# A change to a kernel

A Trainium2 kernel in raw Bass. Each change is traced through the code before it is run; then its result is given, and at the end why.

## The inputs

From the reference program:

~~~python
D_MODEL = 2048
BATCH = 1
SEQ = 256
DEPTH = 1
MIX_WIDTH = D_MODEL
ATT_HEADS = 8
ATT_HEAD_DIM = (MIX_WIDTH // 2) // ATT_HEADS
ATT_WIDTH = ATT_HEADS * ATT_HEAD_DIM
DILATED_CONFIGS = ((128, 1), (512, 4), (2048, 16))
RET_HEADS = 8
RET_V_DIM = (MIX_WIDTH - ATT_WIDTH) // RET_HEADS
RET_K_DIM = RET_V_DIM // 2
RET_QK_WIDTH = RET_HEADS * RET_K_DIM
RET_WIDTH = RET_HEADS * RET_V_DIM
RET_CHUNK = 128
IN_WIDTHS = (ATT_WIDTH, ATT_WIDTH, ATT_WIDTH, RET_QK_WIDTH, RET_QK_WIDTH, RET_WIDTH, RET_WIDTH)
IN_WIDTH = sum(IN_WIDTHS)
IN_SPLITS = tuple(int(i) for i in np.cumsum(IN_WIDTHS)[:-1])
D_FF = ((8 * D_MODEL // 3 + 255) // 256) * 256
N_ADA = 9
EPS = 1e-6
kernel_name = 'hybrid_dilated_attn_retention_macaron_adaln'
_drawn_inputs = setup_inputs
def setup_inputs(seed: int = 0) -> dict:
    key = jax.random.key(seed)
    ks = jax.random.split(key, 16)
    D = D_MODEL
    f32 = jnp.float32
    def nrm(k, shape, scale):
        return jax.random.normal(k, shape, f32) * scale
    def gain(k):
        return 1.0 + 0.01 * jax.random.normal(k, (DEPTH, D), f32)
    return {
        'x': jax.random.normal(ks[0], (BATCH, SEQ, D), f32),
        'c': jax.random.normal(ks[1], (BATCH, D), f32),
        'w_ada': nrm(ks[2], (DEPTH, D, N_ADA * D), 0.5 * D ** -0.5),
        'b_ada': nrm(ks[3], (DEPTH, N_ADA * D), 0.01),
        'g_ffn1': gain(ks[4]),
        'w1_gate': nrm(ks[5], (DEPTH, D, D_FF), D ** -0.5),
        'w1_up': nrm(ks[6], (DEPTH, D, D_FF), D ** -0.5),
        'w1_down': nrm(ks[7], (DEPTH, D_FF, D), D_FF ** -0.5),
        'g_mix': gain(ks[8]),
        'w_in': nrm(ks[9], (DEPTH, D, IN_WIDTH), D ** -0.5),
        'w_out': nrm(ks[10], (DEPTH, MIX_WIDTH, D), MIX_WIDTH ** -0.5),
        'g_ffn2': gain(ks[11]),
        'w2_gate': nrm(ks[12], (DEPTH, D, D_FF), D ** -0.5),
        'w2_up': nrm(ks[13], (DEPTH, D, D_FF), D ** -0.5),
        'w2_down': nrm(ks[14], (DEPTH, D_FF, D), D_FF ** -0.5),
        'g_final': 1.0 + 0.01 * jax.random.normal(ks[15], (D,), f32),
    }
def setup_inputs(seed=0):
    import zlib
    import numpy as np
    out = dict(_drawn_inputs(seed))
    spreads = {}
    factors = {'b_ada': 5.944, 'g_ffn1': 8.0, 'g_mix': 8.0, 'g_ffn2': 8.0, 'g_final': 5.49}
    for name, (base, spread) in spreads.items():
        noise = np.random.default_rng([zlib.crc32(name.encode()), seed]).standard_normal(out[name].shape)
        drawn = base * np.exp(spread * noise) if base else spread * noise
        out[name] = __import__('jax').numpy.asarray(drawn.astype(out[name].dtype))
    for name, factor in factors.items():
        out[name] = (out[name] * factor).astype(out[name].dtype)
    return out
~~~

## The kernel

This version passes the check below. Parts that the changes do not touch are left out, as marked.

~~~python
from contextlib import ExitStack
import numpy as np
import concourse.bass as bass
import concourse.mybir as mybir
F32 = mybir.dt.float32
F32R = mybir.dt.float32r
BF16 = mybir.dt.bfloat16
ALU = mybir.AluOpType
ACT = mybir.ActivationFunctionType
AX = mybir.AxisListType
P = 128
T = 256
D = 2048
DT = D // P
FF = 5632
GW = 512
NT = GW // P
KC = 2
CH = KC * GW
RING = 4
HEADS = 8
DK = 64
MIX_IN = 6144
# ... lines 24 to 28 left out
FA = 6
EARLY = 4
LATE = 2
SLICES = DT // KC
FIRST = 4
PART = 4
GATES = (2, 5, 8)
AQ, AK, AV, RQ, RK, RV, RG = 0, 8, 16, 24, 28, 32, 40
class Group:
    def __init__(self, kind, n, side, chunks, ahead=None, tile0=0, column=0):
        self.kind, self.n, self.side, self.chunks, self.count = kind, n, side, list(chunks), len(chunks)
        self.first, self.last = self.chunks[0], self.chunks[-1]
        self.ahead, self.tile0, self.column = ahead, tile0, column
GATE, UP, DOWN, IN, OUT = "gate", "up", "down", "in", "out"
def plan():
    groups, held, at = [], {}, 0
    numbers = {GATE: 0, UP: 0, DOWN: 0, IN: 0, OUT: 0}
    def add(kind, side, count, first, tile0=0, column=0, chunks=None):
# ... lines 47 to 53 left out
    at = 2 * FIRST * SLICES
# ... lines 55 to 57 left out
    for f in range(2):
        for first, bodies in ((FIRST if f == 0 else 0, FA), (FA, BODIES)):
# ... lines 60 to 63 left out
            tiles = (bodies - (0 if bodies == FA else FA)) * NT
# ... lines 65 to 67 left out
        if f == 0:
# ... lines 69 to 73 left out
            for q in range(4):
                add(OUT, q % 2, SLICES, at, column=q)
                at += SLICES
            marks["ffn2"] = at
    marks["end"] = at
    return groups, marks
GROUPS, MARKS = plan()
WHOLE, PARTED, LATER = GROUPS[:FIRST], GROUPS[FIRST:2 * FIRST], GROUPS[2 * FIRST:]
OPEN_END = 2 * FIRST * SLICES
ADA_FROM = FIRST * (PART + SLICES) - RING
# ... lines 84 to 90 stand in the diff
ADA_ORDER = ([16 * v + k for s in range(SLICES) for v in (1, 0) for k in (2 * s, 2 * s + 1)]
             + [16 * v + k for v in (2, 4, 3, 5, 7, 6, 8) for k in range(DT)])
ADA_PACE = ((ADA_FROM, 0), (MARKS["in"] - 8, 82), (MARKS["in"] + 6, 82), (MARKS["in"] + 33, 91),
            (MARKS["out"], 91), (MARKS["out"] + 20, 96), (MARKS["ffn2"] + 10, 96), (MARKS["ffn2"] + 78, 112))
def ada_chunks():
    at = []
    for (c0, n0), (c1, n1) in zip(ADA_PACE, ADA_PACE[1:]):
        at += [c0 + (c1 - c0) * (i + 1) // (n1 - n0) - 1 for i in range(n1 - n0)]
    return at
ADA_AT = ada_chunks()
ADA_EARLY = SLICES * 4
def vector_done(v):
    return ADA_AT[max(i for i, m in enumerate(ADA_ORDER) if m // DT == v) - ADA_EARLY]
def schedule():
    table = {}
    def put(chunk, *stages):
        table.setdefault(chunk, []).extend(stages)
    def boundary(n, res):
        c0 = NORM_AT[n] - TAIL + 1
        put(c0 - 10, ("warm_root", n))
# ... lines 111 to 128 stand in the diff
        put(vector_done(v) + 1, ("gate_col", layer))
    for n in (1, 2):
        put(NORM_AT[n] - 4, ("mod_scale", n))
    res = 0
    for g in GROUPS:
        e = g.last
        if g.kind == GATE:
# ... lines 136 to 166 left out
    for i, c in enumerate(ROT_AT):
# ... lines 168 to 170 left out
    for h in range(HEADS):
        put(RET_FROM + 2 * h, ("ret_scores", h))
        put(RET_FROM + 2 * h + 1, ("ret_out", h))
        put(RET_FROM + 2 * h + 2, ("stats", h))
# ... lines 175 to 181 stand in the diff
        put(RET_FROM + 20 + p, ("split_ret", p))
    for h in range(4, 8):
# ... lines 184 to 191 stand in the diff
    extra = {NORM_AT[n] + 1 + i: RING + i for n in (1, 2) for i in range(2)}
    slot, before, user, turn = [], [], {}, 0
    for c in range(CHUNKS):
        if c in extra:
            at = extra[c]
        else:
            at, turn = turn % RING, turn + 1
        slot.append(at)
        before.append(user.get(at))
        user[at] = c
# ... lines 202 to 208 stand in the diff
        i = 4 * s
        order += [("ada", i), ("ada", i + 1), ("ada", i + 2), ("w", i), ("w", i + 1), ("ada", i + 3), ("scale", s),
                  ("w", i + 2), ("low", s), ("w", i + 3)]
    i, start, end = 4 * PART, FIRST * PART, ADA_FROM
    pending = None
    for c in range(start, end):
        order.append(("w", c))
# ... lines 216 to 230 left out
def tables():
# ... lines 232 to 234 left out
    at = np.arange(T, dtype=np.float32).reshape(2, P).T[:, :, None]
# ... lines 236 to 239 left out
    count = sum(((dist >= 0) & (dist <= window) & (dist % dilation == 0)).astype(float)
# ... lines 241 to 246 left out
    return np.concatenate([part[n] for n, _ in TABLE], 1).astype(np.float32)
def build(nc, x_in, c_in, w_ada, b_ada, gains_in, g_final, w_all, table_in_hbm, out_t):
    with ExitStack() as ctx:
        def sb(name, shape, dt=F32):
            return ctx.enter_context(nc.sbuf_tensor(name, shape, dt))
# ... lines 252 to 262 stand in the diff
        s3 = sb("scratch3", [P, 2 * GW])
        tab = sb("table", [P, table_in_hbm.shape[1]])
        ada = sb("ada", [P, 9 * DT])
        gain = sb("gains", [P, 3, DT])
        scl = sb("mod_scale", [P, DT])
        c_col = sb("cond_col", [P, DT])
        c_row = sb("cond_row", [P, D])
        gate_row = sb("gate_row", [P, D])
        gate_col = sb("gate_col", [P, DT])
        ssq = sb("sum_squares", [P, 2, 4])
        total = sb("total_squares", [P, 2])
        part = sb("part_mean", [P, 2])
        warm = sb("warm", [P, 4])
        root = sb("root", [P, 2])
        rinv = sb("inverse_root", [P, 2])
        var = sb("var", [P, 3, 2 * HEADS])
        mv = sb("mean_var", [P, 2 * HEADS, 2])
        stats = sb("stats", [P, 2, 6])
        mx = sb("score_max", [P, 2, 2])
# ... lines 282 to 300 stand in the diff
            tb[name] = tab[:, at:at + n]
            at += n
        ident, eps, cos, sin = tb["ident"], tb["eps"], tb["cos"], tb["sin"]
        mask, count = tb["mask"], tb["count"]
        junk = s0[:, :].bitcast(BF16)
# ... lines 306 to 309 left out
        c_turned = sem("c_turned")
# ... lines 311 to 314 left out
        x_in_sem = [sem(f"x_in{t}") for t in range(2)]
        raw_in = [sem(f"raw_in{i}") for i in range(RING)]
        early_in = [sem(f"early_in{i}") for i in range(EARLY)]
        ada_in = [sem(f"ada_in{i}") for i in range(LATE)]
        c_ready = sem("c_ready")
# ... lines 320 to 328 left out
        hid_turned = sem("hid_turned")
        hid_hi = sem("hid_hi")
        hid_ready = sem("hid_ready")
        in_kept = sem("in_kept")
# ... lines 333 to 339 stand in the diff
        mod_hi = sem("mod_hi")
        gained = sem("gained")
        root_ready = sem("root_ready")
        scl_ready = sem("scl_ready")
        xn_ready = sem("xn_ready")
        xt_done = sem("xt_done")
        xt_kept = sem("xt_kept")
        mod_f32 = sem("mod_f32")
        mod_ready = sem("mod_ready")
# ... lines 349 to 385 left out
        def aside(g):
            at = (g.n - PARTED[0].n) * 2 * GW
# ... lines 388 to 395 left out
        def both(buf):
            return buf.rearrange("p (b n) -> p b n", b=2)
        def scaled(q):
            return (s1, s2)[q % 2]
# ... lines 400 to 411 stand in the diff
            hi, lo = (AQ + k, AK + k) if k < HEADS else (RV + k - HEADS, RG + k - HEADS)
            return proj_r[:, hi, :], proj_r[:, lo, :]
        def y_pair(p):
            return proj_r[:, RV + 2 * p:RV + 2 * p + 2, :], proj_r[:, RG + 2 * p:RG + 2 * p + 2, :]
# ... lines 416 to 425 left out
        def _(sp):
            def w_chunk(c):
                if c >= RING:
                    sp.wait_ge(lo_ready, c - RING + 1)
                sp.dma_start(raw[:, c % RING, :], w_all[c]).then_inc(raw_in[c % RING], 16)
            def early_tile(i):
                if i >= EARLY:
                    sp.wait_ge(ada_step, i - EARLY + 1)
                sp.dma_start(ada_early[:, i % EARLY, :], w_ada[i]).then_inc(early_in[i % EARLY], 16)
            def late_tile(i):
                if i - ADA_EARLY >= LATE:
                    sp.wait_ge(ada_step, i - LATE + 1)
                sp.dma_start(araw[:, i % LATE, :], w_ada[i]).then_inc(ada_in[i % LATE], 16)
            def gate_store(layer):
                sp.wait_ge(gate_ready, layer + 1)
                sp.dma_start(gate_hbm[layer].rearrange("(p j) -> p j", j=DT), gate_col[:, :]).then_inc(gate_out, 16)
            def gate_load(layer):
                sp.wait_ge(gate_out, 16 * layer + 16)
                if layer == 0:
                    sp.wait_ge(hid_turned, FIRST)
                else:
                    sp.wait_ge(res_free, (8, 12)[layer - 1])
# ... lines 448 to 458 stand in the diff
            for kind, n in OPENING:
                if kind == "ada" and n >= EARLY:
                    early_tile(n)
                elif kind == "w" and n >= RING:
                    w_chunk(n)
            late = {}
            for i in range(len(ADA_AT) - LATE):
                at = ADA_AT[i] + 8
                for n in (1, 2):
                    if ADA_AT[i] < NORM_AT[n] < ADA_AT[i + LATE]:
                        at = NORM_AT[n] + 12
# ... lines 470 to 475 left out
            for c in range(ADA_FROM, CHUNKS):
                w_chunk(c)
                for i in late.get(c, ()):
                    if c - 12 in (NORM_AT[1], NORM_AT[2]):
                        sp.wait_ge(w_free, c - 12 + 3)
# ... lines 481 to 485 left out
                if c == OPEN_END + 16:
                    sp.wait_ge(hid_f32, FIRST)
                    sp.dma_start(tab[:, EARLY_COLS:], table_in_hbm[:, EARLY_COLS:]).then_inc(table_in, 16)
                if c == CHUNKS - 60:
                    sp.wait_ge(ada_step, 9 * DT)
                    sp.dma_start(c_row[:, :], g_final.to_broadcast([P, D])).then_inc(final_in, 16)
            half = 2 * GW
            for t in range(2):
                sp.wait_ge(out_act, t + 1)
                sp.dma_start(out_t[:, t, 0:half], xs[:, t, 0:half]).then_inc(out_stored, 16)
                sp.wait_ge(out_dve, t + 1)
                sp.dma_start(out_t[:, t, half:], xs[:, t, half:]).then_inc(out_stored, 16)
            sp.wait_ge(out_stored, 64)
        @block.scalar
        def _(act):
            def w_hi(c):
                act.wait_ge(raw_in[c % RING], 16 * (c // RING + 1))
                if BEFORE[c] is not None:
                    act.wait_ge(w_free, BEFORE[c] + 1)
                if SLOT[c] >= RING:
                    act.wait_ge(ada_step, ada_done(c))
                nc.scalar.copy(w_parts(c)[0], raw[:, c % RING, :]).then_inc(hi_ready, 1)
            def set_group_aside(g):
                act.wait_ge(w_free, g.chunks[PART - 1] + 1)
                nc.scalar.copy(both(aside(g)), ps[:, 2 * g.side:2 * g.side + 2, :]).then_inc(set_aside, 1)
            def silu(b):
# ... lines 512 to 516 left out
                act.wait_ge(w_free, g.last + 1)
                if b >= FIRST:
                    act.wait_ge(hid_turned, b - 1)
                nc.scalar.activation(both(hid_buf(b)[:, :]), ps[:, 2 * g.side:2 * g.side + 2, :], ACT.Silu).then_inc(silu_ready, 1)
            def hid_high(b):
                act.wait_ge(hid_turned, b + 1)
                nc.scalar.copy(hid[:, hid_tiles(b), 0:T], by_tile(hid_bank(b), NT)).then_inc(hid_hi, 1)
            def in_keep(i):
                g = IN_GROUPS[i]
                act.wait_ge(w_free, g.last + 1)
                for t in range(2):
                    ins = nc.scalar.copy(proj[:, g.tile0:g.tile0 + NT, t * P:t * P + P],
                                         ps[:, 2 * g.side + t, :].rearrange("p (n i) -> p n i", i=P))
# ... lines 530 to 536 stand in the diff
                                               accum_out=ssq[:, t, q:q + 1])
                ins.then_inc(sq_ready, 1)
            def tail_squares(m):
                n, t = m // 2, m % 2
                act.wait_ge(res_step, 2 * (RES_AT[n] + 3) + t + 1)
                nc.scalar.activation(s2[:, t * GW:t * GW + GW], xs[:, t, 3 * GW:], ACT.Square,
                                     accum_out=ssq[:, t, 3:4]).then_inc(sq_ready, 1)
            def warm_root(n):
                nc.scalar.activation(warm[:, n:n + 1], eps[:, 0:1], ACT.Sqrt)
# ... lines 546 to 552 stand in the diff
                if q >= 2:
                    act.wait_ge(xt_done, 2 * (q - 2) + 2)
                for t in range(2):
                    ins = nc.scalar.activation(xn_buf(t, q), xs[:, t, GW * q:GW * q + GW], ACT.Copy, scale=rinv[:, t:t + 1])
                ins.then_inc(xn_ready, 1)
            def keep_x(j):
                act.wait_ge(xt_done, j + 1)
                nc.scalar.copy(xnt[:, 2 * j:2 * j + 2, :], by_tile(j, 2)).then_inc(xt_kept, 1)
            def modulate_first(j):
                act.wait_ge(const_in, 32)
                act.wait_ge(scl_ready, j + 1)
                act.wait_ge(xt_kept, j + 1)
                if j >= 2:
                    act.wait_ge(mod_ready, j - 1)
                for t, k in enumerate((2 * j, 2 * j + 1)):
                    ins = nc.scalar.activation(plain(j)[:, t * T:t * T + T], xnt[:, k, :], ACT.Identity, scale=scl[:, k:k + 1],
                                               bias=ada[:, k:k + 1])
                ins.then_inc(mod_f32, 1)
# ... lines 571 to 583 stand in the diff
                act.wait_ge(rinv_ready, 6 + t)
                act.wait_ge(gained, 2)
                nc.scalar.activation(xs[:, t, 0:2 * GW], xs[:, t, 0:2 * GW], ACT.Copy, scale=rinv[:, t:t + 1]).then_inc(out_act, 1)
            def keep_qk(n):
                act.wait_ge(qk_turned, n + 1)
                nc.scalar.copy(turned_pair(n), ps[:, 7, :].rearrange("p (n t) -> p n t", t=T)).then_inc(qk_kept, 1)
# ... lines 590 to 594 left out
            def keep_p(h):
# ... lines 596 to 598 left out
                nc.scalar.copy(att_buf(s1, h), ps[:, 5, 0:3 * P]).then_inc(pt_kept, 1)
            def att_hi(h):
                act.wait_ge(ao_done, h + 1)
                nc.scalar.copy(y_split(h)[0], ps[:, 6, 0:T]).then_inc(y_hi, 1)
            def keep_o(h):
                act.wait_ge(ro_done, h + 1)
                nc.scalar.copy(proj[:, RV + h, :], ps[:, 5, 0:T]).then_inc(ro_kept, 1)
            def std(half):
                act.wait_ge(var_ready, half + 1)
                c = slice(HEADS * half, HEADS * half + HEADS)
                nc.scalar.activation(var[:, 2, c], var[:, 1, c], ACT.Sqrt).then_inc(std_ready, 1)
            def silu_g(half):
                act.wait_ge(in_kept, len(IN_GROUPS) - 1 + half)
                g = proj[:, RG + 4 * half:RG + 4 * half + 4, :]
                nc.scalar.activation(g, g, ACT.Silu).then_inc(g_silu, 1)
            def ret_hi(p):
                act.wait_ge(y_turned, p + 1)
                nc.scalar.copy(y_pair(p)[0], by_tile(y_bank(p), 2)).then_inc(y_hi, 1)
            stage = {"silu": silu, "turn_hid": hid_high, "in_keep": in_keep, "squares": squares, "root": take_root,
                     "tail_squares": tail_squares, "warm_root": warm_root, "final": final, "mod": modulate, "turn_qk": keep_qk, "exp": exp, "turn_p": keep_p, "split_att": att_hi,
                     "ret_out": keep_o, "std": std, "silu_g": silu_g, "split_ret": ret_hi}
            act.wait_ge(c_in_sem, 16)
# ... lines 621 to 651 stand in the diff
                if kind == "scale" and n > 0:
                    pending = n
                elif kind == "w" and n >= FIRST:
                    w_hi(n)
                    if pending is not None:
                        modulate_first(pending)
# ... lines 658 to 667 left out
        def _(dve):
# ... lines 669 to 673 left out
            def w_lo(c):
                dve.wait_ge(hi_ready, c + 1)
                hi, lo = w_parts(c)
                nc.vector.tensor_tensor(lo, raw[:, c % RING, :], hi.bitcast(F32), ALU.subtract).then_inc(lo_ready, 1)
            def ada_tile(i):
                if i < ADA_EARLY:
                    dve.wait_ge(early_in[i % EARLY], 16 * (i // EARLY + 1))
                    src = ada_early[:, i % EARLY, :]
                else:
                    dve.wait_ge(ada_in[i % LATE], 16 * ((i - ADA_EARLY) // LATE + 1))
# ... lines 684 to 687 left out
                nc.vector.tensor_tensor_reduce(junk, src, c_row[:, :], 1.0, ada[:, m:m + 1], ALU.mult, ALU.add,
                                               ada[:, m:m + 1]).then_inc(ada_step, 1)
            def set_gate(layer):
                v = GATES[layer]
                dve.wait_ge(ada_step, max(i for i, m in enumerate(ADA_ORDER) if m // DT == v) + 1)
                if layer > 0:
                    dve.wait_ge(gate_out, 16 * layer)
                nc.vector.tensor_scalar(gate_col[:, :], ada[:, v * DT:v * DT + DT], (0.5, 1.0, 0.5)[layer], None,
                                        ALU.mult).then_inc(gate_ready, 1)
            def mod_scale(n, tiles=slice(0, DT), done=None):
                v = 3 * n + 1
                dve.wait_ge(ada_step, max(i for i, m in enumerate(ADA_ORDER) if m // DT in (v, v - 1)) + 1 if n else done)
                nc.vector.scalar_tensor_tensor(out=scl[:, tiles], in0=ada[:, v * DT + tiles.start:v * DT + tiles.stop], scalar=1.0,
                                               in1=gain[:, n, tiles], op0=ALU.add, op1=ALU.mult).then_inc(scl_ready, 1)
            def gate_sum(b):
                g = group(GATE, b)
                dve.wait_ge(w_free, g.last + 1)
                nc.vector.tensor_tensor(both(aside(g)), ps[:, 2 * g.side:2 * g.side + 2, :], both(aside(g)),
                                        ALU.add).then_inc(gate_summed, 1)
            def product(b):
                g, gate = group(UP, b), hid_source(b)
                dve.wait_ge(w_free, g.last + 1)
# ... lines 710 to 714 left out
                nc.vector.tensor_tensor(both(gate), both(gate), up, ALU.mult).then_inc(hid_f32, 1)
            def hid_low(b):
                dve.wait_ge(hid_hi, b + 1)
                tiles = hid_tiles(b)
                nc.vector.tensor_tensor(hid[:, tiles, T:2 * T], by_tile(hid_bank(b), NT), hid[:, tiles, 0:T].bitcast(F32),
                                        ALU.subtract).then_inc(hid_ready, 1)
            def residual(r):
                g = RES_GROUPS[r]
                cols = slice(GW * g.column, GW * g.column + GW)
                dve.wait_ge(w_free, g.last + 1)
# ... lines 725 to 732 left out
                for t in range(2):
                    nc.vector.tensor_tensor(xs[:, t, cols], xs[:, t, cols], s1[:, t * GW:t * GW + GW],
                                            ALU.add).then_inc(res_step, 1)
            def tail_residual(m):
# ... lines 737 to 741 left out
                else:
                    dve.wait_ge(w_free, g.last + 1)
                dve.wait_ge(res_step, 2 * r + t)
                part_sum = s1[:, t * GW:t * GW + GW]
                ins = nc.vector.tensor_tensor(part_sum, ps[:, 2 * g.side + t, :], gate_row[:, cols], ALU.mult)
                if t == 0:
                    then(ins)
                else:
                    ins.then_inc(res_free, 1)
# ... lines 751 to 757 stand in the diff
                n, t = m // 2, m % 2
                dve.wait_ge(root_ready, 2 * n + t)
                ins = nc.vector.reciprocal(rinv[:, t:t + 1], root[:, t:t + 1])
# ... lines 761 to 767 stand in the diff
                    ins = nc.vector.tensor_tensor(xs[:, t, cols], xs[:, t, cols], c_row[:, cols], ALU.mult)
                ins.then_inc(gained, 1)
            def final(t):
                if t == 0:
                    dve.wait_ge(gained, 3)
                x = xs[:, t, 3 * GW:]
                nc.vector.scalar_tensor_tensor(out=x, in0=x, scalar=rinv[:, t:t + 1], in1=c_row[:, 3 * GW:],
                                               op0=ALU.mult, op1=ALU.mult)
# ... lines 776 to 784 stand in the diff
                dve.wait_ge(mod_hi, j + 1)
                pair = xsp[:, 2 * j:2 * j + 2, :]
# ... lines 787 to 797 stand in the diff
                dve.wait_ge(sc_done, h + 1)
                if h >= 2:
                    dve.wait_ge(pt_done, h - 1)
                else:
                    dve.wait_ge(ada_step, ada_done(HEADS_FROM + 1))
                e = att_buf(s0, h)
                nc.vector.scalar_tensor_tensor(out=e, in0=ps[:, 4, 0:3 * P], scalar=ATT_SCALE, in1=mask,
                                               op0=ALU.mult, op1=ALU.add).then_inc(sc_masked, 1)
# ... lines 806 to 808 left out
                nc.vector.tensor_scalar(nmx[:, h % 2, :], mx[:, h % 2, :], -1.0, None, ALU.mult).then_inc(max_ready, 1)
# ... lines 810 to 821 left out
            def att_lo(h):
                dve.wait_ge(y_hi, h + 1)
                hi, lo = y_split(h)
                nc.vector.tensor_tensor(lo, ps[:, 6, 0:T], hi.bitcast(F32), ALU.subtract).then_inc(y_ready, 1)
            def rotated(i):
                dve.wait_ge(in_kept, RQ // NT + i + 1)
# ... lines 828 to 837 left out
                nc.vector.tensor_tensor(x, u, v, ALU.add).then_inc(rot_kept, 1)
            def decayed(h):
# ... lines 840 to 844 left out
                nc.vector.tensor_tensor(a[:, T:T + P], ps[:, 4, T:T + P], dec[:, 0:P], ALU.mult).then_inc(ra_kept, 1)
# ... lines 846 to 851 left out
            def inverse_var(half):
                c = slice(HEADS * half, HEADS * half + HEADS)
                then(nc.vector.tensor_scalar(var[:, 0, c], mv[:, c, 1], EPS, None, ALU.add))
                nc.vector.reciprocal(var[:, 1, c], var[:, 0, c]).then_inc(var_ready, 1)
# ... lines 856 to 861 left out
            def gated(h):
                dve.wait_ge(g_silu, h // 4 + 1)
                g = proj[:, RG + h, :]
                nc.vector.tensor_tensor(g, proj[:, RV + h, :], g, ALU.mult).then_inc(y_ret, 1)
            def ret_lo(p):
                dve.wait_ge(y_hi, HEADS + p + 1)
                hi, lo = y_pair(p)
                nc.vector.tensor_tensor(lo, by_tile(y_bank(p), 2), hi.bitcast(F32), ALU.subtract).then_inc(y_ready, 1)
            stage = {"ada": ada_tile, "gate_col": set_gate, "mod_scale": mod_scale, "gate_sum": gate_sum, "product": product, "hid_lo": hid_low,
                     "residual": residual, "tail_residual": tail_residual, "partial": partial, "inverse": inverse,
# ... lines 872 to 887 stand in the diff
                    mod_scale(0, slice(2 * n, 2 * n + 2), 4 * n + 4)
                else:
                    low_first(n)
            for c in range(ADA_FROM - RING, CHUNKS):
# ... lines 892 to 897 left out
        def _(pe):
            def product_chunk(c, x, k0, bank, first, last, tokens=(0, 1)):
                whole, rest = w_parts(c)
                for k in range(k0, k0 + KC):
                    at = (k - k0) * GW
                    hi, lo = whole[:, at:at + GW], rest[:, at:at + GW]
# ... lines 904 to 914 left out
            def mixed(k, t):
                hi, lo = y_split(k)
                return hi[:, t * P:t * P + P], lo[:, t * P:t * P + P]
            def banks_free(g):
# ... lines 919 to 924 left out
                else:
                    pe.wait_ge(res_free, RES_GROUPS.index(g) + 1)
            def turn_hid(b):
# ... lines 928 to 934 left out
                h, turned = hid_source(b), by_tile(hid_bank(b), NT)
                for n in range(NT):
                    for t in range(2):
                        ins = nc.tensor.transpose(turned[:, n, t * P:t * P + P], h[:, t * GW + n * P:t * GW + n * P + P], ident)
                ins.then_inc(hid_turned, 1)
            def turn_x(j):
                pe.wait_ge(xn_ready, j // 2 + 1)
                x = scaled(j // 2)
                for k in (2 * j, 2 * j + 1):
                    for t in range(2):
# ... lines 945 to 958 stand in the diff
                    pe.wait_ge(in_kept, AK // NT + n // NT + 1)
                else:
                    pe.wait_ge(rot_kept, 2)
                if n >= 1:
# ... lines 963 to 968 left out
            def scores(h):
# ... lines 970 to 976 left out
                nc.tensor.matmul(ps[:, 4, P:3 * P], q[:, P:T], k, start=True, stop=True).then_inc(sc_done, 1)
# ... lines 978 to 985 left out
            def attend(h):
                pe.wait_ge(pt_kept, h + 1)
                pe.wait_ge(in_kept, AV // NT + h // NT + 1)
# ... lines 989 to 994 left out
            def ret_scores(h):
# ... lines 996 to 1003 left out
                nc.tensor.matmul(ps[:, 4, T:T + P], k[:, P:T], q[:, P:T], start=True, stop=True).then_inc(ra_done, 1)
            def ret_out(h):
                pe.wait_ge(ra_kept, h + 1)
                pe.wait_ge(in_kept, RV // NT + h // NT + 1)
# ... lines 1008 to 1014 left out
                nc.tensor.matmul(ps[:, 5, P:T], a[:, T:T + P], v[:, P:T], start=False, stop=True).then_inc(ro_done, 1)
            def turn_y(p):
# ... lines 1017 to 1030 left out
            def operand(g, i):
                if g.kind in (GATE, UP) and g.n < FIRST:
                    pe.wait_ge(mod_ready, i + 1)
# ... lines 1034 to 1044 left out
            def chunk(g, i):
# ... lines 1046 to 1054 left out
                product_chunk(c, operand(g, i), KC * i, 2 * g.side, begins, i == g.count - 1)
                for name, n in SCHEDULE.get(c, ()):
                    if name in stage:
                        stage[name](n)
            def tail(g, n):
                for t in range(2):
                    for i in range(g.count - TAIL, g.count):
# ... lines 1062 to 1069 stand in the diff
                        ins.then_inc(half_done, 1)
            def head(g, n):
                banks_free(g.ahead)
                for t in range(2):
# ... lines 1074 to 1091 stand in the diff
                for i in slices:
                    for g in groups:
                        chunk(g, i)
            norm = 0
            for g in LATER:
                start, end = 0, g.count
                if g.first - 1 in (NORM_AT[1], NORM_AT[2]):
                    norm += 1
                    head(g, norm)
                    start = TAIL
                if g.last in NORM_AT.values():
# ... lines 1103 to 1109 stand in the diff
RES_AT = {1: 4, 2: 8, 3: 16}
TAIL_NUMBER = {7: 1, 11: 2, 19: 3}
def chunks(w):
    k, n = w.shape
    return w.reshape(k // (KC * P), KC, P, n // GW, GW).transpose(3, 0, 2, 1, 4).reshape(n // GW, k // (KC * P), P, CH)
# ... lines 1115 to 1122 left out
        if g.kind in (GATE, UP):
# ... lines 1124 to 1132 left out
def ada_in_order(w):
    w = w.T.reshape(9, D, D)
    tiles = [w[v].reshape(P, DT, D).transpose(1, 0, 2) if v in GATES else w[v].reshape(DT, P, D) for v in range(9)]
# ... lines 1136 to 1162 left out
~~~

## The check

Each version is built for the chip and then run in the instruction-level simulator with its race detector on. The run must end, and the outputs must be finite and agree with the reference within bounds. A version can fail by a data race, a semaphore race, a deadlock, NaN or inf, wrong values, a read of memory that it has not written, or a refusal by the build. The simulator fills memory that was never written with NaN and refuses most reads of bytes that still belong to an earlier tile.

## Change 1, to the kernel above

~~~diff
--- before.py
+++ after.py
@@ -84,7 +84,10 @@
 CHUNKS = MARKS["end"]
 NORM_AT = {1: MARKS["in"] - 1, 2: MARKS["ffn2"] - 1, 3: CHUNKS - 1}
 TAIL = 4
-UNITS = ((0, 0), (0, 1), (1, 0), (1, 1), (0, 2), (1, 2), (0, 3), (1, 3))
+QUARTERS = ((0, 0), (0, 1), (1, 0), (1, 1), (0, 2), (1, 2), (0, 3), (1, 3))
+UNITS = ((0, 0, 2), (0, 2, 2), (0, 4, 4), (1, 0, 2), (1, 2, 2), (1, 4, 4), (0, 8, 4), (1, 8, 4), (0, 12, 4), (1, 12, 4))
+NU = len(UNITS)
+FREED = {q: max(i for i, (t, k, _) in enumerate(UNITS) if QUARTERS.index((t, k // 4)) == q - 4) + 1 for q in range(4, 8)}
 HEADS_FROM = MARKS["in"] + 35
 ROT_AT = (MARKS["in"] + 57, MARKS["in"] + 65)
 RET_FROM = MARKS["in"] + 71
@@ -111,18 +114,18 @@
         sums = [(("tail_residual", 2 * res + t), ("tail_squares", 2 * n + t), ("root", 2 * n + t), ("inverse", 2 * n + t))
                 for t in range(2)]
         def units(name, *numbers):
-            return [(name, 8 * n + u) for u in numbers]
+            return [(name, (n, u)) for u in numbers]
         if n == 3:
             put(c0 + 3, *sums[0], ("final", 0), *sums[1], ("final", 1))
             return
         put(c0 + 1, *sums[0][1:3])
-        put(c0 + 2, sums[0][0], sums[0][3], *units("xn", 0, 1), *units("mod", 0, 1))
-        put(c0 + 3, *units("split_x", 0), sums[1][0], *units("split_x", 1), *sums[1][1:], *units("xn", 2, 3),
-            *units("mod", 2, 3))
-        put(c0 + 4, *units("split_x", 2, 3), *units("xn", 4, 5, 6, 7), *units("mod", 4, 5))
-        put(c0 + 5, *units("split_x", 4, 5), *units("mod", 6))
-        put(c0 + 6, *units("split_x", 6), *units("mod", 7))
-        put(c0 + 7, *units("split_x", 7))
+        put(c0 + 2, sums[0][0], sums[0][3], *units("xn", 0, 1), *units("mod", 0, 1, 2))
+        put(c0 + 3, *units("split_x", 0, 1), sums[1][0], *units("split_x", 2), *sums[1][1:], *units("xn", 2, 3),
+            *units("mod", 3, 4, 5))
+        put(c0 + 4, *units("split_x", 3, 4, 5), *units("xn", 4, 5, 6, 7), *units("mod", 6, 7))
+        put(c0 + 5, *units("split_x", 6, 7), *units("mod", 8))
+        put(c0 + 6, *units("split_x", 8), *units("mod", 9))
+        put(c0 + 7, *units("split_x", 9))
     for i, c in enumerate(ADA_AT):
         put(c, ("ada", ADA_EARLY + i))
     for layer, v in enumerate(GATES):
@@ -175,7 +178,7 @@
     put(RET_FROM + 9, ("std", 0))
     for h in range(4):
         put(RET_FROM + 11 + h, ("norm_o", h))
-    put(RET_FROM + 17, ("silu_g", 0), ("std", 1))
+    put(RET_FROM + 17, ("std", 1), ("silu_g", 0))
     for p in range(2):
         put(RET_FROM + 18 + p, ("gated", 2 * p), ("gated", 2 * p + 1))
         put(RET_FROM + 19 + p, ("turn_y", p))
@@ -184,8 +187,8 @@
         put(RET_FROM + 17 + h // 2, ("norm_o", h))
     for p in range(2, 4):
         put(RET_FROM + 25, *([("silu_g", 1)] if p == 2 else []), ("gated", 2 * p), ("gated", 2 * p + 1))
-        put(RET_FROM + 25 + p - 1, ("turn_y", p))
-        put(RET_FROM + 25 + p - 1, ("split_ret", p))
+        put(RET_FROM + 25 + p, ("turn_y", p))
+        put(RET_FROM + 25 + p, ("split_ret", p))
     return table
 SCHEDULE = schedule()
 def ring():
@@ -202,7 +205,7 @@
     return slot, before
 SLOT, BEFORE = ring()
 def opening():
-    order = [("ada", i) for i in range(4)] + [("scale", 0), ("w", 0), ("low", 0)]
+    order = [("ada", 0), ("ada", 1), ("inverse", 0), ("ada", 2), ("ada", 3), ("scale", 0), ("w", 0), ("low", 0)]
     order += [("w", 1), ("ada", 4), ("w", 2), ("ada", 5), ("w", 3), ("ada", 6), ("w", 4), ("w", 5), ("ada", 7), ("scale", 1),
               ("w", 6), ("low", 1), ("w", 7)]
     for s in range(2, PART):
@@ -252,11 +255,15 @@
         def sem(name):
             return ctx.enter_context(nc.semaphore(name))
         gate_hbm = nc.dram_tensor("gate_rows", (3, D), F32).ap()
-        xs = sb("residual", [P, 2, D])
+        HID_BYTES = FA * NT * 2 * T * 4
+        assert HID_BYTES == (MIX_IN // P) * T * 4 == EARLY * D * 4 + DT * T * 4
+        low = (nc.sbuf_base + 31) // 32 * 32
+        sb("stationary", [P, HID_BYTES // 4])
         xsp = sb("x_split", [P, DT, 2 * T], F32R)
-        raw = sb("w_raw", [P, RING, CH])
         whi = sb("w_hi", [P, RING, CH], F32R)
         wlo = sb("w_lo", [P, RING, CH], F32R)
+        xs = sb("residual", [P, 2, D])
+        raw = sb("w_raw", [P, RING, CH])
         s0 = sb("scratch0", [P, 2 * GW])
         s1 = sb("scratch1", [P, 2 * GW])
         s2 = sb("scratch2", [P, 2 * GW])
@@ -282,19 +289,16 @@
         nmx = sb("neg_max", [P, 2, 2])
         den = sb("den", [P, 2, 2])
         rden = sb("rden", [P, 2, 2])
-        HID_BYTES = FA * NT * 2 * T * 4
-        assert HID_BYTES == (MIX_IN // P) * T * 4 == EARLY * D * 4 + DT * T * 4
-        top = (nc.sbuf_usable_end - HID_BYTES) // 512 * 512
-        late_at = top - LATE * D * 4
+        late_at = (nc.sbuf_usable_end - LATE * D * 4) // 512 * 512
         assert nc.sbuf_base <= late_at, (nc.sbuf_base, late_at)
         araw = nc.alloc_sbuf_tensor_at("ada_raw", [P, LATE, D], F32, offset=late_at)
         whx = nc.alloc_sbuf_tensor_at("w_hi_ahead", [P, 2, CH], F32R, offset=late_at)
         wlx = nc.alloc_sbuf_tensor_at("w_lo_ahead", [P, 2, CH], F32R, offset=late_at + 2 * CH * 4)
-        hid = nc.alloc_sbuf_tensor_at("hidden", [P, FA * NT, 2 * T], F32R, offset=top)
-        proj = nc.alloc_sbuf_tensor_at("projections", [P, MIX_IN // P, T], F32, offset=top)
-        proj_r = nc.alloc_sbuf_tensor_at("projections_split", [P, MIX_IN // P, T], F32R, offset=top)
-        ada_early = nc.alloc_sbuf_tensor_at("ada_early", [P, EARLY, D], F32, offset=top)
-        xnt = nc.alloc_sbuf_tensor_at("x_turned", [P, DT, T], F32, offset=top + EARLY * D * 4)
+        hid = nc.alloc_sbuf_tensor_at("hidden", [P, FA * NT, 2 * T], F32R, offset=low)
+        proj = nc.alloc_sbuf_tensor_at("projections", [P, MIX_IN // P, T], F32, offset=low)
+        proj_r = nc.alloc_sbuf_tensor_at("projections_split", [P, MIX_IN // P, T], F32R, offset=low)
+        ada_early = nc.alloc_sbuf_tensor_at("ada_early", [P, EARLY, D], F32, offset=low)
+        xnt = nc.alloc_sbuf_tensor_at("x_turned", [P, DT, T], F32, offset=low + EARLY * D * 4)
         ps = ctx.enter_context(nc.psum_tensor("banks", [P, 8, 512], F32))
         tb, at = {}, 0
         for name, n in TABLE:
@@ -333,7 +337,6 @@
         res_free = sem("res_free")
         res_step = sem("res_step")
         sq_ready = sem("sq_ready")
-        sq1_ready = sem("sq1_ready")
         part_ready = sem("part_ready")
         rinv_ready = sem("rinv_ready")
         half_done = sem("half_done")
@@ -400,12 +403,24 @@
         def w_parts(c):
             at = SLOT[c]
             return (whi[:, at, :], wlo[:, at, :]) if at < RING else (whx[:, at - RING, :], wlx[:, at - RING, :])
-        def unit(m):
-            return (m // 8, *UNITS[m % 8], m % 8)
+        def unit_count(m):
+            return SLICES + NU * (m[0] - 1) + m[1] + 1
         def xn_buf(t, q):
             return scaled(q)[:, t * GW:t * GW + GW]
-        def xn_count(m):
-            return 4 + m - 8 + 1
+        def xn_count(n, t, q):
+            return 4 + 8 * (n - 1) + QUARTERS.index((t, q)) + 1
+        def turned(u):
+            t, k, count = UNITS[u]
+            return ps[:, 4 + QUARTERS.index((t, k // 4)) % 4, k % 4 * P:(k % 4 + count) * P]
+        def plain_unit(u):
+            t, k, count = UNITS[u]
+            at = 512 * (QUARTERS.index((t, k // 4)) % 2) + k % 4 * P
+            return s3[:, at:at + count * P]
+        def last_before(n, u):
+            quarter = QUARTERS.index((UNITS[u][0], UNITS[u][1] // 4)) - 2
+            if quarter < 0:
+                return SLICES + NU * (n - 1)
+            return SLICES + NU * (n - 1) + max(i for i, (t, k, _) in enumerate(UNITS) if QUARTERS.index((t, k // 4)) == quarter) + 1
         def plain(j):
             return s3[:, 512 * (j % 2):512 * (j % 2) + 512]
         def y_split(k):
@@ -448,11 +463,13 @@
                 sp.dma_start(gate_row[:, :], gate_hbm[layer:layer + 1].to_broadcast([P, D])).then_inc(gate_in, 16)
             sp.dma_start(c_col[:, :], c_in).then_inc(c_in_sem, 16)
             sp.dma_start(tab[:, 0:EARLY_COLS], table_in_hbm[:, 0:EARLY_COLS]).then_inc(ident_in, 16)
-            sp.dma_start(xs[:, 0, :], x_in[:, 0, :]).then_inc(x_in_sem[0], 16)
+            early_tile(0)
             sp.dma_start(ada[:, :], b_ada).then_inc(const_in, 16)
             sp.dma_start(gain[:, :, :], gains_in).then_inc(const_in, 16)
+            sp.dma_start(xs[:, 0, :], x_in[:, 0, :]).then_inc(x_in_sem[0], 16)
+            early_tile(1)
             sp.dma_start(xs[:, 1, :], x_in[:, 1, :]).then_inc(x_in_sem[1], 16)
-            for i in range(EARLY):
+            for i in range(2, EARLY):
                 early_tile(i)
             for c in range(RING):
                 w_chunk(c)
@@ -530,7 +547,7 @@
                 ins.then_inc(in_kept, 1)
             def squares(m):
                 n, q = m // 4, m % 4
-                act.wait_ge(sq_ready, 5 * n - 4 + q)
+                act.wait_ge(sq_ready, 5 * n - 3 + q)
                 for t in range(2):
                     act.wait_ge(res_step, 2 * (RES_AT[n] + q) + t + 1)
                     ins = nc.scalar.activation(s3[:, t * GW:t * GW + GW], xs[:, t, GW * q:GW * q + GW], ACT.Square,
@@ -546,7 +563,7 @@
             def take_root(m):
                 n, t = m // 2, m % 2
                 act.wait_ge(part_ready, n)
-                act.wait_ge(sq_ready, 5 * n - 4 + 3 + t + 1)
+                act.wait_ge(sq_ready, 5 * n - 3 + 3 + t + 1)
                 nc.scalar.activation(root[:, t:t + 1], ssq[:, t, 3:4], ACT.Sqrt, bias=part[:, t:t + 1],
                                      scale=1.0 / D).then_inc(root_ready, 1)
             def normed_first(q):
@@ -571,13 +588,14 @@
                 act.wait_ge(mod_f32, j + 1)
                 nc.scalar.copy(xsp[:, 2 * j:2 * j + 2, 0:T], plain(j).rearrange("p (n t) -> p n t", t=T)).then_inc(mod_hi, 1)
             def modulate(m):
-                n, t, q, u = unit(m)
+                n, u = m
+                t, k0, tiles = UNITS[u]
                 act.wait_ge(scl_ready, SLICES + n)
-                act.wait_ge(xt_done, m + 1)
-                act.wait_ge(mod_ready, m - 1)
-                for i in range(4):
-                    k = 4 * q + i
-                    ins = nc.scalar.activation(plain(u)[:, i * P:i * P + P], ps[:, 4 + u % 4, i * P:i * P + P], ACT.Identity,
+                act.wait_ge(xt_done, unit_count(m))
+                act.wait_ge(mod_ready, last_before(n, u))
+                for i in range(tiles):
+                    k = k0 + i
+                    ins = nc.scalar.activation(plain_unit(u)[:, i * P:i * P + P], turned(u)[:, i * P:i * P + P], ACT.Identity,
                                                scale=scl[:, k:k + 1], bias=ada[:, 3 * n * DT + k:3 * n * DT + k + 1])
                 ins.then_inc(mod_f32, 1)
             def final(t):
@@ -621,31 +639,31 @@
             nc.scalar.activation(c_col[:, :], c_col[:, :], ACT.Silu).then_inc(c_col_ready, 1)
             act.wait_ge(ident_in, 16)
             warm_root(0)
-            act.wait_ge(x_in_sem[0], 16)
-            nc.scalar.activation(ps[:, 0:4, :].rearrange("p b n -> p (b n)"), xs[:, 0, :], ACT.Square,
-                                 accum_out=ssq[:, 0, 0:1]).then_inc(sq_ready, 1)
             act.wait_ge(c_turned, 1)
-            nc.scalar.copy(c_row[:, :], ps[:, 4:8, :].rearrange("p b n -> p (b n)")).then_inc(c_ready, 1)
-            act.wait_ge(sq_ready, 1)
-            act.wait_ge(sq1_ready, 1)
+            nc.scalar.copy(c_row[:, 0:D // 2], ps[:, 4:6, :].rearrange("p b n -> p (b n)")).then_inc(c_ready, 1)
+            for t in range(2):
+                act.wait_ge(x_in_sem[t], 16)
+                nc.scalar.activation(ps[:, 0:4, :].rearrange("p b n -> p (b n)"), xs[:, t, :], ACT.Square,
+                                     accum_out=ssq[:, t, 0:1]).then_inc(sq_ready, 1)
+                act.wait_ge(sq_ready, t + 1)
             nc.scalar.activation(root[:, :], ssq[:, :, 0], ACT.Sqrt, bias=eps[:, 0:1], scale=1.0 / D).then_inc(root_ready, 1)
             act.wait_ge(rinv_ready, 1)
             normed_first(0)
             normed_first(1)
             keep_x(0)
             keep_x(1)
+            w_hi(0)
+            modulate_first(0)
             normed_first(2)
             keep_x(2)
             keep_x(3)
+            w_hi(1)
             normed_first(3)
-            w_hi(0)
-            modulate_first(0)
             keep_x(4)
             keep_x(5)
-            w_hi(1)
+            w_hi(2)
             keep_x(6)
             keep_x(7)
-            w_hi(2)
             w_hi(3)
             pending = None
             for kind, n in OPENING:
@@ -751,7 +769,7 @@
                     dve.wait_ge(res_free, r + 1)
                 nc.vector.tensor_tensor(xs[:, t, cols], xs[:, t, cols], part_sum, ALU.add).then_inc(res_step, 1)
             def partial(n):
-                dve.wait_ge(sq_ready, 5 * n - 1)
+                dve.wait_ge(sq_ready, 5 * n)
                 then(nc.vector.tensor_reduce(total[:, :], ssq[:, :, 0:3], AX.X, ALU.add))
                 nc.vector.tensor_scalar(part[:, :], total[:, :], 1.0 / D, EPS, ALU.mult, ALU.add).then_inc(part_ready, 1)
             def inverse(m):
@@ -761,7 +779,7 @@
                 ins.then_inc(rinv_ready, 1)
                 dve.wait_ge(rinv_ready, 2 * n + t)
             def final_gain(q):
-                dve.wait_ge(sq_ready, 5 * 3 - 4 + q + 1)
+                dve.wait_ge(sq_ready, 5 * 3 - 3 + q + 1)
                 dve.wait_ge(final_in, 16)
                 cols = slice(GW * q, GW * q + GW)
                 for t in range(2):
@@ -776,9 +794,10 @@
                 x = xs[:, t, 2 * GW:3 * GW]
                 nc.vector.tensor_scalar(x, x, rinv[:, t:t + 1], None, ALU.mult).then_inc(out_dve, 1)
             def normed(m):
-                n, t, q, u = unit(m)
+                n, (t, q) = m[0], QUARTERS[m[1]]
                 if q >= 2:
-                    dve.wait_ge(xt_done, 8 * n + UNITS.index((t, q - 2)) + 1)
+                    last = max(u for u, (half, k, _) in enumerate(UNITS) if half == t and k // 4 == q - 2)
+                    dve.wait_ge(xt_done, unit_count((n, last)))
                 nc.vector.tensor_scalar(xn_buf(t, q), xs[:, t, GW * q:GW * q + GW], rinv[:, t:t + 1], None,
                                         ALU.mult).then_inc(xn_ready, 1)
             def low_first(j):
@@ -787,11 +806,11 @@
                 nc.vector.tensor_tensor(pair[:, :, T:2 * T], plain(j).rearrange("p (n t) -> p n t", t=T),
                                         pair[:, :, 0:T].bitcast(F32), ALU.subtract).then_inc(mod_ready, 1)
             def split_x(m):
-                n, t, q, u = unit(m)
-                y = plain(u).rearrange("p (n t) -> p n t", t=P)
-                hi = xsp[:, 4 * q:4 * q + 4, t * P:t * P + P]
-                lo = xsp[:, 4 * q:4 * q + 4, T + t * P:T + t * P + P]
-                dve.wait_ge(mod_f32, m + 1)
+                t, k, tiles = UNITS[m[1]]
+                y = plain_unit(m[1]).rearrange("p (n t) -> p n t", t=P)
+                hi = xsp[:, k:k + tiles, t * P:t * P + P]
+                lo = xsp[:, k:k + tiles, T + t * P:T + t * P + P]
+                dve.wait_ge(mod_f32, unit_count(m))
                 then(nc.vector.tensor_copy(hi, y))
                 nc.vector.tensor_tensor(lo, y, hi.bitcast(F32), ALU.subtract).then_inc(mod_ready, 1)
             def mask_scores(h):
@@ -872,16 +891,16 @@
                      "final_gain": final_gain, "final": final, "xn": normed, "split_x": split_x, "mask": mask_scores,
                      "probs": probs, "split_att": att_lo, "rotate": rotated, "ret_scores": decayed, "stats": head_stats,
                      "std": inverse_var, "norm_o": norm_o, "gated": gated, "split_ret": ret_lo}
-            dve.wait_ge(x_in_sem[1], 16)
-            nc.vector.tensor_tensor_reduce(junk, xs[:, 1, :], xs[:, 1, :], 1.0, 0.0, ALU.mult, ALU.add,
-                                           ssq[:, 1, 0:1]).then_inc(sq1_ready, 1)
-            dve.wait_ge(root_ready, 1)
-            nc.vector.reciprocal(rinv[:, :], root[:, :]).then_inc(rinv_ready, 1)
-            dve.wait_ge(c_ready, 1)
+            dve.wait_ge(c_turned, 2)
+            nc.vector.tensor_copy(c_row[:, D // 2:], ps[:, 6:8, :].rearrange("p b n -> p (b n)")).then_inc(c_ready, 1)
+            dve.wait_ge(c_ready, 2)
             dve.wait_ge(const_in, 32)
             for kind, n in OPENING:
                 if kind == "ada":
                     ada_tile(n)
+                elif kind == "inverse":
+                    dve.wait_ge(root_ready, 1)
+                    nc.vector.reciprocal(rinv[:, :], root[:, :]).then_inc(rinv_ready, 1)
                 elif kind == "w":
                     w_lo(n)
                 elif kind == "scale":
@@ -945,14 +964,16 @@
                         ins = nc.tensor.transpose(ps[:, j, k % 2 * T + t * P:k % 2 * T + t * P + P],
                                                   x[:, t * GW + k % 4 * P:t * GW + k % 4 * P + P], ident)
                 ins.then_inc(xt_done, 1)
-            def turn_unit(m):
-                n, t, q, u = unit(m)
-                pe.wait_ge(xn_ready, xn_count(m))
-                if u >= 4:
-                    pe.wait_ge(mod_f32, m - 3)
-                x = xn_buf(t, q)
-                for i in range(4):
-                    ins = nc.tensor.transpose(ps[:, 4 + u % 4, i * P:i * P + P], x[:, i * P:i * P + P], ident)
+            def turn_unit(n, u):
+                t, k, tiles = UNITS[u]
+                quarter = QUARTERS.index((t, k // 4))
+                pe.wait_ge(xn_ready, xn_count(n, t, k // 4))
+                if quarter >= 4:
+                    pe.wait_ge(mod_f32, SLICES + NU * (n - 1) + FREED[quarter])
+                x = xn_buf(t, k // 4)
+                for i in range(tiles):
+                    at = (k % 4 + i) * P
+                    ins = nc.tensor.transpose(turned(u)[:, i * P:i * P + P], x[:, at:at + P], ident)
                 ins.then_inc(xt_done, 1)
             def turn_qk(n):
                 if n < HEADS:
@@ -1062,8 +1083,8 @@
                         if t == 0:
                             pe.wait_ge(lo_ready, g.chunks[i] + 1)
                         if t == 1 and i == g.count - 1 and n < 3:
-                            turn_unit(8 * n)
-                            turn_unit(8 * n + 1)
+                            for u in range(3):
+                                turn_unit(n, u)
                         ins = product_chunk(g.first + i, halves(hid) if g.kind == DOWN else mixed, KC * i, 2 * g.side, False,
                                             i == g.count - 1, (t,))
                     if t == 0:
@@ -1074,18 +1095,22 @@
                     for i in range(TAIL):
                         if t == 0:
                             pe.wait_ge(lo_ready, g.first + i + 1)
-                            if i >= 2:
-                                turn_unit(8 * n + i)
-                        if i % 2 == 0:
-                            pe.wait_ge(mod_ready, 8 * n + 2 * t + i // 2 + 1)
+                            if i == 2:
+                                turn_unit(n, 3)
+                                turn_unit(n, 4)
+                            elif i == 3:
+                                turn_unit(n, 5)
+                        if (t, 2 * i) in [unit[:2] for unit in UNITS]:
+                            pe.wait_ge(mod_ready, unit_count((n, [unit[:2] for unit in UNITS].index((t, 2 * i)))))
                         product_chunk(g.first + i, halves(xsp), KC * i, 2 * g.side, i == 0, False, (t,))
                         if t == 1:
-                            turn_unit(8 * n + TAIL + i)
+                            turn_unit(n, 6 + i)
             pe.wait_ge(ident_in, 16)
             pe.wait_ge(c_col_ready, 1)
             for k in range(DT):
                 ins = nc.tensor.transpose(ps[:, 4 + k // 4, k % 4 * P:k % 4 * P + P], c_col[:, k:k + 1].to_broadcast([P, P]), ident)
-            ins.then_inc(c_turned, 1)
+                if k % 8 == 7:
+                    ins.then_inc(c_turned, 1)
             for j in range(8):
                 turn_x(j)
             for groups, slices in ((PARTED, range(PART)), (WHOLE, range(SLICES)), (PARTED, range(PART, SLICES))):
@@ -1103,7 +1128,7 @@
                     end -= TAIL
                 for i in range(start, end):
                     if start and i % 2 == 0:
-                        pe.wait_ge(mod_ready, 8 * norm + min(i + 2, 8))
+                        pe.wait_ge(mod_ready, unit_count((norm, 7 if i == TAIL else NU - 1)))
                     chunk(g, i)
                 if end < g.count:
                     tail(g, norm + 1)
~~~

### Trace

1. The hunks in order.
- `QUARTERS`, ten `UNITS`, `NU` and `FREED` replace eight units.
- The `units` schedule keys become tuples, and the xn/mod/split_x order is re-cut.
- `std 1` goes before `silu_g 0`. `turn_y` and `split_ret` for p=2,3 move one chunk later.
- OPENING gains `("inverse", 0)`.
- SBUF: `stationary` is reserved low, the hid/proj/ada_early/xnt views sit at `low`, and `late_at` goes to the top.
- `sq1_ready` goes, and the `sq_ready` constants rise by one.
- The helpers `unit_count`, `turned`, `plain_unit` and `last_before` appear.
- SP's opening DMAs are reordered.
- The ACT opening does both squares and half of `c_row`; DVE copies the other half; `c_turned` counts to 2.
- `turn_unit`, `tail` and `head` use ten units in banks 4 to 7.

2. Space. HID_BYTES = 6·4·512·4 = 49152 bytes. It leaves the top and enters as `stationary` at the bottom, and `late_at` moves up by the same 49152. The sum changes only by up to 31 bytes of alignment. `stationary` is never accessed by name, so the views at `low` are its only users. xnt begins at low+32768 and is 16384 long, which ends exactly at 49152. The ahead buffers take 2·8192 = 16384 = LATE·D·4.

3. `sq_ready`. The opening now gives 2, and each n gives three squares plus two tail squares. n=1, q=0 waits 5−3 = 2; `partial(1)` waits 5 = 2+3; `take_root` waits 6 and 7. n=2 begins at 7 = 10−3. `final_gain(0)` waits 13 = 12+1. The two opening squares write the same banks 0 to 3, with `act.wait_ge(sq_ready, t + 1)` between them. All counts agree.

4. Opening, `c_row`. PE increments `c_turned` at k=7 (banks 4, 5 done) and k=15 (banks 6, 7). ACT reads `ps[:, 4:6, :]` after 1 while PE writes 6 and 7, which are different banks. DVE reads 6:8 after 2. `dve.wait_ge(c_ready, 2)` needs both increments, so either order serves. Could `turn_x(4)` overwrite bank 4 early? It needs `xn_ready` 3, behind `rinv_ready`, which DVE gives after `c_ready` 2. Closed.

5. Opening, deadlock. DVE runs ada 0, ada 1, inverse (waits `root_ready`), ada 2, ada 3, scale 0, w 0, low 0. ACT reaches the root without needing DVE, then does `normed_first(0)`, `normed_first(1)`, `keep_x(0)`, `keep_x(1)`, `w_hi(0)` and `modulate_first(0)`, which waits scl_ready 1. The four early tiles need no ada_step. `normed_first(2)` needs xt_done 2, and `normed_first(3)` needs 4; PE runs its turns straight through. SP issues tiles 0, 1, then `range(2, EARLY)`, so all four are loaded. The ACT and SP loops skip "inverse". No cycle appears.

6. Late schedule. `std` against `silu_g` is an order on ACT; the root needs `var_ready` 2 from DVE, which does not wait on `silu_g 0` before it. `turn_y(2)` and `turn_y(3)` land at RET_FROM+27 and +28, which is in+98 and in+99. The IN groups take 96 chunks, so these are out+2 and out+3. Pairs 2 and 3 are used as k=12 to 15, at slices 6 and 7, after both turns. The bodies of `turn_y` and `y_bank` are left out.

7. Ten-unit counters. `unit_count((1,0))` = 8+0+0+1 = 9; the eight `turn_x` give xt_done 8, so it is right. (1,9) gives 18, (2,0) gives 19. FREED: quarter 4→2, 5→3, 6→5, 7→6. `turn_unit(1,6)` into bank 4 waits mod_f32 10, meaning u0 and u1 are read. `last_before(1,3)` = 8+2 and u9 gives 8+8, so each s3 half is released by the right split. `xn_count(1,0,0)` = 5, `xn_count(1,1,3)` = 12.

8. Head products. At t=0 the pairs (0,0), (0,2), (0,4) wait for u0, u1, u2; t=1 waits for u3, u4, u5. Slice 4 waits for u7 (k 8 to 11 in both halves) and slice 6 for u9. DVE's order (split 0, 1, second tail residual, split 2, xn 2, 3, then split 3 to 5) meets PE's turns 3 to 5 without a cycle. The tuple keys match the new signatures.

9. PSUM sharing by half-units. `turned(u)` gives u0 bank 4 columns 0 to 255 and u1 bank 4 columns 256 to 511; u3 and u4 share bank 6 likewise. PE runs `for u in range(3): turn_unit(n, u)`, and `ins.then_inc(xt_done, 1)` follows each unit. Could ACT read bank 4 while PE still writes it? `modulate((1,0))` waits `act.wait_ge(xt_done, 9)`, the end of u0 only, and then reads `turned(0)`. PE's u1 waits `xn_ready` 5, already met for u0, and has no mod_f32 wait, since its quarter is 0 (`if quarter >= 4`).

10. Does anything else order the two? `modulate((1,0))` also waits for scl_ready 9 and mod_ready 8, both independent of PE's u1. ACT's preceding stages wait on root work, finished before xn could make u0 possible. So u1's two transposes and ACT's two activations of u0 are unordered and run next to each other. The bytes are disjoint, but all 128 partitions and the bank are the same. The Trainium skill, on the PSUM page, states that two engines in one bank and quadrant collide whichever columns they touch, with wrong data or PSUM_COLLISION. The old unit was a full bank with one increment at its end, so it had no such overlap.

11. The same holds for u3 and u4: the head runs `turn_unit(n, 3)` then `turn_unit(n, 4)`, and `modulate((n,3))` waits only for u3's count. Units 6 to 9 fill whole banks with one increment each, so those close.

12. Weighing. Counters, opening order, space and SBUF release all close. What stays open is ACT reading banks 4 and 6 while PE writes the other half, first met at the boundary n=1. No wait orders the pair. Whether the detector judges PSUM by bank or by bytes decides the result; judged by bank, this is a bank conflict. The forecast is a race report there, with a pass as the alternative if disjoint columns are accepted.

Verdict before the run: it fails with a data race (chance of passing: 40 in 100).

### Result

The version failed with a data race.

~~~text
PsumBankConflict: PSUM bank conflict (core 0): Activation READ(banks) and the earlier PE WRITE(banks) both use PSUM bank 4, partitions 0-31, and nothing orders them: the earlier instruction is PE instruction #3302 and engine Activation is only synchronized with PE instructions through #3300.
Prior Instruction I-10478 :  PE Matmult out=[dt.float32@banks_set+2432:[[4096, 128], [1, 128]]] in=[dt.float32@table_set:[[3458, 128], [1, 128]], dt.float32@scratch1_set+384:[[1024, 128], [1, 128]]] start_tensor_calc=True stop_tensor_calc=True is_transpose=True tile_size=(128, 128) tile_position=(0, 0)  update:S[xt_done]++1
Current Instruction I-2672 : ACT Activation wait:S[mod_ready]>=8 out=[dt.float32@scratch3_set:[[1024, 128], [1, 128]]] in=[dt.float32@banks_set+2048:[[4096, 128], [1, 128]], dt.float32@ada_set+48:[[144, 128], [1, 1]], dt.float32@mod_scale_set:[[16, 128], [1, 1]], 0] func=ActivationFunctionType.Identity 
~~~

## Trying a fix

Steps 9 to 11 found it: PE #3302 is u1's closing transpose in bank 4, while ACT's I-2672 reads u0 there, synchronized only through #3300. Modulation must wait for the last unit of its quarter, which covers banks 4 and 6 and keeps all ten units.

~~~diff
--- before.py
+++ after.py
@@ -592,5 +592,6 @@
                 t, k0, tiles = UNITS[u]
                 act.wait_ge(scl_ready, SLICES + n)
-                act.wait_ge(xt_done, unit_count(m))
+                last = max(i for i, (half, k, _) in enumerate(UNITS) if (half, k // 4) == (t, k0 // 4))
+                act.wait_ge(xt_done, unit_count((n, last)))
                 act.wait_ge(mod_ready, last_before(n, u))
                 for i in range(tiles):
~~~

At n=1, u0 and u1 now wait for xt_done 10, and u3 and u4 for 13; the other units keep their counts. PE issues each pair back to back on one xn_ready count, with no mod_f32 wait between, so no cycle arises. FREED still guards reuse of banks 4 to 7. The remaining risk is a later fault hidden until now, in left-out bank users or the retimed turn_y stages. A pass is likely. Chance of passing: 83 in 100.

The patched version passed the check.

The run confirms the new `xt_done` wait, though not on a chip. The patch cures the fault for both pairs; bank 6 was not tested alone. It gives up reading unit 0 or 3 while PE turns its partner, and keeps the finer splits. "Modulation must wait" is too strong: `turn_unit` could instead hold units 1 and 4 until `mod_f32` counts units 0 and 3, an untried place.

## Why change 1 failed

The rule, from the message and the Trainium skill's PSUM page, is that two engines may not be unordered on one PSUM bank and the same 32 partitions, whichever columns they touch. Before the change a unit filled its bank and gave one increment at its end. A run on a chip would go wrong when the two overlap: the PSUM page measures wrong reads at disjoint columns too.

The trace in hindsight. The forecast was right, and by the real cause. Steps 9 and 10 decided it, and step 11 rightly extended it to units 3 and 4, which the message does not name; the patched version covers both pairs.

The result settles the doubt in step 12, "Whether the detector judges PSUM by bank or by bytes": by bank and partitions. With the pairs ordered, the counts of steps 3 and 7 and the opening of steps 4 and 5 passed the check as they stood.

Step 6 rested on the left-out bodies of `turn_y` and `y_bank`, and step 2 on the builder placing `stationary` at `low`.

To carry over. When a PSUM tile filled by PE is split into smaller units with an increment each, check that the reader on another engine is ordered against every unit written into that bank on the same group of 32 partitions, not only against the one whose columns it reads.
